# A change to a kernel

A Trainium2 kernel in raw Bass. Each change is traced through the code before it is run; then its result is given, and at the end why.

## The inputs

From the reference program:

~~~python
D_MODEL = 1024
BATCH = 1
SEQ = 256
DEPTH = 1
CTX_LEN = 256
GRID_W = 64
D_MIX = D_MODEL
RW_WIDTH = D_MIX // 2
RW_HEAD = 64
RW_HEADS = RW_WIDTH // RW_HEAD
DECAY_LORA = 64
AAA_LORA = 64
MLA_WIDTH = D_MIX - RW_WIDTH
MLA_HEADS = 8
QK_NOPE = 64
QK_ROPE = 32
QK_DIM = QK_NOPE + QK_ROPE
V_HEAD = MLA_WIDTH // MLA_HEADS
Q_LORA = 384
KV_LORA = 256
AXIS_DIM = QK_ROPE // 2
ROPE_THETA = 10000.0
Q_BLOCK = 128
NORM_EPS = 1e-6
LNX_EPS = 64e-5
ATTN_SCALE = QK_DIM ** -0.5
N_SHIFT = 3 * RW_WIDTH + 2 * DECAY_LORA + 2 * AAA_LORA
MLA_LAT = Q_LORA + KV_LORA + QK_ROPE
D_IN = N_SHIFT + RW_WIDTH + MLA_LAT + MLA_WIDTH
SPLITS = (N_SHIFT, N_SHIFT + RW_WIDTH, N_SHIFT + RW_WIDTH + MLA_LAT)
DEPTH_2 = 2
CHUNK = 64
N_META = 16
N_HEADS = 8
N_KV_HEADS = 2
HEAD_DIM = 128
KV_GROUP = N_HEADS // N_KV_HEADS
ATTN_WIDTH = N_HEADS * HEAD_DIM
IDX_HEADS = 8
IDX_DIM = 64
TOPK_MAX = 256
Q_BLOCK_2 = 64
RNN_WIDTH = D_MODEL
RNN_BLOCKS = 8
RNN_BLOCK_DIM = RNN_WIDTH // RNN_BLOCKS
def setup_inputs(seed=0):
    out = dict(first_inputs(seed))
    for name, value in second_inputs(seed + 1).items():
        if name != "x":
            out[name + "_2"] = value
    return out
def setup_inputs(seed=0):
    import zlib
    import numpy as np
    out = dict(_drawn_inputs(seed))
    spreads = {}
    factors = {'rw_w2': 7.85,
     'rw_a0': 3.393,
     'rw_kk': 3.256,
     'rw_ka': 3.158,
     'rw_lnx_g': 2.97,
     'rw_lnx_b': 4.525,
     'mla_q_norm_g': 8.0,
     'mla_kv_norm_g': 5.397,
     'mix_norm_g_2': 2.793,
     'q_norm_g_2': 8.0,
     'k_norm_g_2': 8.0,
     'rnn_ba_2': 8.0,
     'rnn_bx_2': 8.0,
     'conv_dw_b_2': 4.258,
     'conv_ln_g_2': 6.856,
     'conv_ln_b_2': 6.216,
     'ffn_norm_g_2': 4.344}
    for name, (base, spread) in spreads.items():
        noise = np.random.default_rng([zlib.crc32(name.encode()), seed]).standard_normal(out[name].shape)
        drawn = base * np.exp(spread * noise) if base else spread * noise
        out[name] = jnp.asarray(drawn.astype(out[name].dtype))
    for name, factor in factors.items():
        out[name] = (out[name] * factor).astype(out[name].dtype)
    return out
~~~

## The kernel

This version passes the check below. Parts that the changes do not touch are left out, as marked.

~~~python
from contextlib import ExitStack
import numpy as np
import concourse.bass as bass
from concourse import mybir
F32 = mybir.dt.float32
ALU = mybir.AluOpType
ACT = mybir.ActivationFunctionType
AX_X = mybir.AxisListType.X
P = 128
D = 1024
KD = D // P
TX = 256
T1 = 2 * TX
META = 16
# ... lines 15 to 17 left out
CH = 64
NCH = T1 // CH
# ... lines 20 to 44 left out
def key_tiles(t):
    return [(at, min(n, KEYS[t] - at)) for at, n in KT if at < KEYS[t]]
# ... lines 47 to 57 left out
def place(spec, name):
    at = 0
    for known, n in spec:
        if known == name:
            return at, n
        at += n
    raise KeyError(name)
def over(ap, n):
    return ap.unsqueeze(1).broadcast_to((ap.shape[0], n, ap.shape[1]))
def along(ap, n):
    return ap.unsqueeze(2).broadcast_to((ap.shape[0], ap.shape[1], n))
def build(nc, x_h, const0_h, const1_h, const2_h, param1_h, param2_h, meta_h, w1_h, w2_h, out_h):
    with ExitStack() as ctx:
        def sb(name, shape):
            return ctx.enter_context(nc.sbuf_tensor(name, shape, F32))
        def sem(name):
            return ctx.enter_context(nc.semaphore(name))
        PS = ctx.enter_context(nc.psum_tensor("PS", [P, 8, 512], F32))
        ring = sb("ring", [P, RING, SLOT])
# ... lines 77 to 80 left out
        H = sb("H", [P, KD, T2])
# ... lines 82 to 89 left out
        def cut(base, *shape):
            n = int(np.prod(shape))
            assert base + n <= ARENA, (base, n)
            return shaped(arena[:, base:base + n], *shape)
# ... lines 94 to 97 left out
        def const(buffer, spec, name, *shape):
            at, n = place(spec, name)
            return shaped(buffer[:, at:at + n], *(shape or (n,)))
        ident, ones = const(c0, CONST0, "ident"), const(c0, CONST0, "ones")
        def level_mask(d, l):
            i = 6 * d + l
            return H[:, i // 4, META + CH * (i % 4):META + CH * (i % 4) + CH]
        eye = H[:, 3, META:META + CH]
        blk, perm32 = const(cst, CONST1, "blk"), const(cst, CONST1, "perm32")
        mcos, msin = const(cst, CONST1, "mcos"), const(cst, CONST1, "msin")
        mask, lev = const(cst, CONST1, "mask", 2, 128), const(cst, CONST1, "lev", 6, CH)
# ... lines 109 to 126 left out
        BKF = cut(16640, 2, 4, NCH, 2, CH)
        low = cut(23808, 1024)
        KSS, KSC = cut(16640, 4, T1), cut(18688, 4, T1)
        YF = cut(30976, 2, 4, TX)
        USH = cut(30976, 4, T1)
        DT, GATES = cut(33024, 2, 4, 512), (cut(37120, 4, T1), cut(28928, 4, T1))
        WDIAG = cut(28928, 2, 4, P)
        TA, TB = (cut(33024 + i * 2048, 4, T1) for i in range(2))
        QM, KM, VM = cut(24832, 8, TX), cut(26880, 8, T1), cut(30976, 4, 512)
        PTM, PM, MT1 = cut(37120, 2, 4, TX), cut(10496, 4, 512), cut(10496, 3, 512)
        LSQ, LSK = cut(28928, 3, TX), cut(29696, 2, T1)
        lent = ring[:, :, :].rearrange("p a b -> p (a b)")
        def lend(i, *shape):
# ... lines 140 to 146 stand in the diff
        AR, EX = [cut(at, 2, 4, 2, CH) for at in (14592, 37120, 10496)], cut(7936, 2, 4, CH)
        SC, MOD, G1 = small(0, KD, 2), small(16, 24, 2), small(64, KD, 2)
        C0, KA1, PC = small(80, 14), small(96, 4), small(100, 2, 4, NCH)
        EPSN = small(252, 2)
        FM = small(168, KD)
        MNEG, MSUM, MRS = small(204, 16), small(220, 16), small(236, 16)
        cosa, sina, cosi, sini = (const(cst, CONST2, n) for n in ("cosa", "sina", "cosi", "sini"))
        adm = const(cst, CONST2, "adm", 3, T2)
        q2 = [{n: const(par2[:, l, :], PARAM2, n) for n, _ in PARAM2} for l in range(LAYERS)]
        conv_w = [const(par2[:, l, :], PARAM2, "conv_w", KD, 4) for l in range(LAYERS)]
        dw_w = [const(par2[:, l, :], PARAM2, "dw_w", KD, 31) for l in range(LAYERS)]
        NT = cut(0, KD, T2)
# ... lines 159 to 192 left out
        consts_in, consts1_in, params_in, x_in = (
            sem("consts_in"), sem("consts1_in"), sem("params_in"), sem("x_in"))
        slot_in = [sem(f"slot_in{i}") for i in range(RING)]
        tile_made, tile_kept = sem("tile_made"), sem("tile_kept")
        lora_in = sem("lora_in")
        c_sig, c_silu = sem("c_sig"), sem("c_silu")
        sq_ready, sums_ready, root_ready, mod_made = (
            sem("sq_ready"), sem("sums_ready"), sem("root_ready"), sem("mod_made"))
        h_ready = sem("h_ready")
        lat_sq, lat_sums, lat_root, lat_normed = (
            sem("lat_sq"), sem("lat_sums"), sem("lat_root"), sem("lat_normed"))
        mq_made, mq_kept, mk_made, mk_kept, mv_made, mv_kept = (
            sem("mq_made"), sem("mq_kept"), sem("mk_made"), sem("mk_kept"), sem("mv_made"), sem("mv_kept"))
        swap_made, roped = sem("swap_made"), sem("roped")
        ms_made, ms_max, ms_exp, mp_ready, mpt_made, mpt_kept, mo_made, mo_kept = (
            sem("ms_made"), sem("ms_max"), sem("ms_exp"), sem("mp_ready"), sem("mpt_made"),
            sem("mpt_kept"), sem("mo_made"), sem("mo_kept"))
        shifted, tanh_ready, bias_ready, lora_made, lora_kept = (
            sem("shifted"), sem("tanh_ready"), sem("bias_ready"), sem("lora_made"), sem("lora_kept"))
        dir_ready, gates_scaled = sem("dir_ready"), sem("gates_scaled")
        kk_sq, kk_sums, kk_var, kk_root = sem("kk_sq"), sem("kk_sums"), sem("kk_var"), sem("kk_root")
        pool_keys = sem("pool_keys")
        keys_ready, bon_in, bon_sums = sem("keys_ready"), sem("bon_in"), sem("bon_sums")
        steps_over, vt_made, vt_kept = sem("steps_over"), sem("vt_made"), sem("vt_kept")
# ... lines 217 to 223 stand in the diff
        SPENT = 2 * list(SCAN_COUNTS.values())
        pn_in, pn_mean, pn_sq, pn_var, pn_root, rw_ready = (
            sem("pn_in"), sem("pn_mean"), sem("pn_sq"), sem("pn_var"), sem("pn_root"), sem("rw_ready"))
        x1_made, x1_kept = sem("x1_made"), sem("x1_kept")
        fn_sq, fn_sums, fn_root = sem("fn_sq"), sem("fn_sums"), sem("fn_root")
        def weights(n, *shape):
            return shaped(ring[:, n % RING, 0:int(np.prod(shape))], *shape)
        def slot_wait(pe, n):
            pe.wait_ge(slot_in[n % RING], 16 * (n // RING + 1))
        def halves(h):
            return slice(64 * h, 64 * h + 64)
        def by_chunk(ap):
            return ap.rearrange("p c (n t) -> p (c n) t", t=CH)
# ... lines 237 to 241 left out
        for i in range(14):
            WIN_TILES.append((P, T1, USH[:, i % 4, :], ACT.Copy))
        for i in range(4):
            WIN_TILES.append((P, TX, REST[:, i, :], ACT.Silu))
        for i in range(3):
            WIN_TILES.append((P, TX, REST[:, 4 + i, :], ACT.Copy))
        for i in range(2):
            WIN_TILES.append((P, T1, KVL[:, i, :], ACT.Copy))
        WIN_TILES.append((32, T1, KVL[64:96, 2, :], ACT.Copy))
        for i in range(4):
            WIN_TILES.append((P, TX, REST[:, 7 + i, :], ACT.Silu))
        def keep_mla(act, j):
# ... lines 254 to 257 left out
            nc.scalar.activation(PTM[:, h % 2, :, P * t:P * t + P],
                                 PS[:, 6 + j % 2, :].rearrange("p (s q) -> p s q", s=4),
                                 ACT.Copy).then_inc(mpt_kept, 1)
        def mla_product(pe, h):
# ... lines 262 to 264 left out
            else:
                pe.wait_ge(SCAN[h]["exps_made"], 1)
            for s in range(4):
                last = nc.tensor.matmul(PS[halves(h % 2), h % 2, 0:TX], VM[:, s, 64 * h:64 * h + 64],
                                        PTM[:, h % 2, s, :], start=s == 0, stop=s == 3)
            last.then_inc(mo_made, 1)
        def mla_out(dve, h):
            dve.wait_ge(mo_made, h + 1)
            o = REST[halves(h % 2), 7 + h // 2, :]
            nc.vector.tensor_tensor(o, o, PS[halves(h % 2), h % 2, 0:TX], ALU.mult).then_inc(mo_kept, 1)
        KSQ, RSK = cut(30136, 2, T2), cut(30680, 2, T2)
        consts2_in, params2_in, fm_ready, fn_added, mix_in, h_made = (
            sem("consts2_in"), sem("params2_in"), sem("fm_ready"), sem("fn_added"), sem("mix_in"), sem("h_made"))
        out_in = sem("out_in")
# ... lines 279 to 285 left out
        L = dict(zip(LAYER_COUNTS, zeroed))
# ... lines 287 to 298 left out
        def slot_free(sp, n):
            if n < WIN:
                sp.wait_ge(tile_made, n + 1)
            elif n < UQ:
                sp.wait_ge(tile_made, WIN + 2 * (n - WIN) + 2)
            elif n < WO1:
                sp.wait_ge(mv_made, 4)
            elif n < R1:
                sp.wait_ge(x1_made, 2 * (n - WO1) + 2)
            else:
# ... lines 309 to 318 left out
                elif FF_S <= i < DN_S:
                    sp.wait_ge(L["up_made"], B["up_made"] + 2 * ((i - FF_S) // 2) + 2)
                elif i >= DN_S:
# ... lines 322 to 330 left out
        def tensor_layers(pe, l):
# ... lines 332 to 372 left out
            for i in range(8):
# ... lines 374 to 379 left out
                if 2 <= i < 6:
# ... lines 381 to 387 left out
                    for j in range(4):
                        h = 4 * g + j
                        last = mm(PS[:, 4 + j, nk], QIb[halves(h % 2), h // 2, META + P * t:META + P * t + P],
                                  KIb[halves(h % 2), nk], start=True, stop=True)
# ... lines 392 to 399 left out
            for i in range(4):
                if i == 3:
                    pe.wait_ge(L["qk_read"], B["qk_read"] + 3)
                    pe.wait_ge(L["kept"], B["kept"] + V_M + 2)
                    for t, (at, n) in enumerate(KT):
                        for g in range(2):
                            last = nc.tensor.transpose(PS[0:n, 4 + t, P * g:P * g + P], VR[:, g, at:at + n], ident)
# ... lines 407 to 427 left out
            R = rounds(l)
            each = 12 // len(R)
            for r, (t, g) in enumerate(R):
# ... lines 431 to 437 left out
                project(GT_S + each * r, GT_M + 2 * each * r, NQ)
                pe.wait_ge(L["prob"], B["prob"] + r + 1)
                for j in range(4):
                    for s, (at, n) in enumerate(key_tiles(t)):
                        last = nc.tensor.transpose(PS[0:n, 4 + j, P * s:P * s + rows], SB[0:rows, j, at:at + n],
                                                   ident[0:rows, 0:rows])
                last.then_inc(L["pt_made"], 1)
                for i in range(1, each):
                    project(GT_S + each * r + i, GT_M + 2 * (each * r + i), NQ)
# ... lines 447 to 522 left out
        def scalar_layers(act, l):
# ... lines 524 to 552 left out
            for i in range(4):
                keep(QI_M + i, QIb[:, i, NQ], ACT.Copy)
            def swap_halves(out, src, n):
                for lo in range(0, src.shape[0], 2 * n):
                    a(out[lo:lo + n], src[lo + n:lo + 2 * n], ACT.Copy, scale=-1.0)
                    last = a(out[lo + n:lo + 2 * n], src[lo:lo + n], ACT.Copy)
                return last
            act.wait_ge(L["made"], B["made"] + KI_M + 1)
            a(WT, PS[64:72, KI_M % 4, NW], ACT.Copy)
            for h in range(2):
                last = a(KIb[halves(h), :], PS[0:64, KI_M % 4, NW], ACT.Copy)
# ... lines 564 to 567 left out
            for i in range(8):
                if i == 1:
                    act.wait_ge(L["wi_made"], B["wi_made"] + 1)
                    a(WI.rearrange("p t h -> p (t h)"), PS[:, 4, 0:16], ACT.Copy).then_inc(L["wi_kept"], 1)
# ... lines 572 to 577 left out
                for f in range(2):
                    m = CV_M + 2 * i + f
                    c = 2 * (i // 2) + f
                    if i % 2 == 0:
                        keep(m, CVA[:, c, 30:], ACT.Copy, nw=NW)
                    else:
                        keep(m, CVG[:, c, :], ACT.Sigmoid, nw=NW)
            for i in range(8):
                keep(Q_M + i, Qb[:, i, NQ], ACT.Copy)
            for i in range(2):
                keep(K_M + i, Kb[:, i, :], ACT.Copy, nw=NW)
# ... lines 589 to 592 left out
            for i in range(2):
                keep(V_M + i, VR[:, i, :], ACT.Copy, nw=NW)
            for i in range(8):
                if i == 7:
                    for t, (_, rows) in enumerate(KT):
                        act.wait_ge(L["v_turned"], B["v_turned"] + t + 1)
                        a(Vb[0:rows, t, :], PS[0:rows, 4 + t, 0:256], ACT.Copy).then_inc(L["v_kept"], 1)
                keep(XR_M + i, XR[:, i, 3:], ACT.Copy, nw=NW)
# ... lines 601 to 628 left out
            R = rounds(l)
            each = 2 * (12 // len(R))
            for r, (t, g) in enumerate(R):
# ... lines 632 to 640 left out
                for i in range(2):
                    keep(GT_M + each * r + i, GT[:, each * r + i, NQ], ACT.Sigmoid)
                act.wait_ge(L["pt_made"], B["pt_made"] + r + 1)
                for j in range(4):
                    h = 4 * g + j
                    whole = sum(n == P for _, n in key_tiles(t))
                    if whole:
                        last = a(PT[:, 0:whole, h, first:first + rows],
                                 PS[:, 4 + j, 0:P * whole].rearrange("p (s q) -> p s q", q=P), ACT.Copy)
                    for s, (_, n) in enumerate(key_tiles(t)):
                        if n < P:
                            last = a(PT[0:n, s, h, first:first + rows], PS[0:n, 4 + j, P * s:P * s + rows], ACT.Copy)
# ... lines 653 to 660 left out
                for i in range(2, each):
                    keep(GT_M + each * r + i, GT[:, each * r + i, NQ], ACT.Sigmoid)
            for h in range(8):
                act.wait_ge(L["o_made"], B["o_made"] + h + 1)
                a(AT[:, h, NQ], PS[:, 4 + h % 4, NQ], ACT.Copy).then_inc(L["o_kept"], 1)
# ... lines 666 to 694 left out
        def vector_layers(dve, l):
# ... lines 696 to 769 left out
            tt(RL[:, :, NQ], RL[:, :, NQ], over(SINR[:, NQ], 4), ALU.mult)
            tt(QIb[:, :, NQ], QIb[:, :, NQ], over(COSR[:, NQ], 4), ALU.mult)
# ... lines 772 to 817 left out
            for b in range(3):
# ... lines 819 to 822 left out
                tt(TQ[:, 0:n, nw], TQ[:, 0:n, nw], over(sina[:, nw], n), ALU.mult)
                tt(to, to, over(cosa[:, nw], n), ALU.mult)
# ... lines 825 to 851 left out
            R = rounds(l)
            conv_until = (68, 80, 86, 90, 92, 94, 106, 124) if len(R) == 6 else (68, 80, 88, 92, 98, 124)
            conv_work(*conv_until[0:2])
            for r, (t, g) in enumerate(R):
# ... lines 856 to 862 left out
                stt(s, PS[0:rows, 4:8, 0:nk], ATT_SCALE, over(bias, 4), ALU.mult, ALU.add)
                dr()
                v.tensor_reduce(NM[0:rows], s, axis=AX_X, op=ALU.max, negate=True).then_inc(L["max"], 1)
                at, to = conv_until[r + 1:r + 3]
                conv_work(at, min(at + 2, to))
# ... lines 868 to 871 left out
                conv_work(min(at + 2, to), to)
                if len(R) == 6:
                    if r == 1:
                        rnn_inputs()
                    elif r in (2, 3):
                        rnn_scan(4 * (r - 2), 4 * (r - 1))
                elif r == 0:
                    rnn_inputs()
                elif r in (1, 2):
# ... lines 881 to 883 left out
        def vector_branches(dve, l):
# ... lines 885 to 889 left out
            for i in range(32):
                b, f = divmod(i, 8)
                if i == 4:
                    dve.wait_ge(L["conv_sum"], B["conv_sum"] + 1)
                    stt(CVG[:, :, NQ], over(PS[:, 4, NQ], 8), -1.0 / D, CVG[:, :, NQ], ALU.mult, ALU.add
# ... lines 895 to 898 left out
                if i == 9:
                    dve.wait_ge(L["conv_root"], B["conv_root"] + 1)
                    tt(CVG[:, :, NQ], CVG[:, :, NQ], over(TQ[:, 0, NQ], 8), ALU.mult).then_inc(L["conv_normed"], 1)
# ... lines 902 to 905 left out
                elif b < 3:
# ... lines 907 to 935 left out
        def heads(c):
            return slice(CH * c, CH * c + CH)
        def scan_values(pe):
            for n in range(NCH):
                for c in range(4):
                    for h in range(2):
                        last = nc.tensor.matmul(PS[halves(1 - h), 4 + n // 2, 256 * (n % 2) + CH * c:256 * (n % 2) + CH * c + CH],
                                                SH[halves(h), 8 + c, CH * n:CH * n + CH], ident[halves(h), halves(h)],
# ... lines 944 to 946 left out
        def chunk_sums(pe, n, banks):
            for q in range(4):
                for d in range(2):
                    c = chunk_at(d, n)
                    t = halves(c % 2)
                    last = nc.tensor.matmul(PS[:, banks[d], P * q:P * q + P], DT[t, d, c // 2, P * q:P * q + P], mask[t, d, :],
                                            start=True, stop=True)
                    if q == 3:
                        last.then_inc(SCAN[d]["sums_made"], 1)
        def chunk_exps(act, n, d, bank):
            S = SCAN[d]
            act.wait_ge(S["sums_made"], n + 1)
            sums = PS[:, bank, :].rearrange("p (c s t) -> p c s t", c=4, s=2)
            nc.scalar.activation(PC[:, d, :, chunk_at(d, n)], sums[:, :, 1, CH - 1 if d == 0 else 0], ACT.Exp, scale=-DECAY)
            nc.scalar.activation(AR[n % 3][:, d].rearrange("p c s t -> p (c s t)"), PS[:, bank, :], ACT.Exp, scale=-DECAY)
            nc.scalar.activation(EX[:, d], sums[:, :, 1, :], ACT.Exp, scale=DECAY).then_inc(S["exps_made"], 1)
        def prepare(dve, n, d):
            v, S, c = nc.vector, SCAN[d], chunk_at(d, n)
            dve.wait_ge(S["exps_made"], n + 1)
            ar = AR[n % 3][:, d]
            v.scalar_tensor_tensor(ar[:, :, 0, :], ar[:, :, 0, :], -1.0,
                                   KK[:, c // 4:8:2, CH * (c % 4):CH * (c % 4) + CH], ALU.mult, ALU.mult)
            v.tensor_tensor(ar[:, :, 1, :], ar[:, :, 1, :], SH[:, 0:4, heads(c)], ALU.mult).then_inc(S["prepared"], 1)
        GROWN = (1, 0)
        def columns(w, l, s):
            return w.rearrange("p (a s b) -> p a s b", s=2, b=1 << l)[:, :, s, :]
# ... lines 973 to 980 stand in the diff
                pe.wait_ge(S["bk_ready"], n + 1)
                if n == 1:
                    pe.wait_ge(S["exps_made"], 2)
                elif n:
                    pe.wait_ge(S["u_kept"], n - 1)
                for q, h in each:
                    a, b, o = AR[n % 3][halves(h), d, q, 0, :], BKF[halves(h), d, q, c, h, :], halves(h)
                    mm(PS[o, 4 * d + 2, heads(q)], a, b, start=True, stop=True)
                    last = mm(PS[o, 4 * d + 2, heads(4 + q)], b, a, start=True, stop=True)
                last.then_inc(S["a_made"], 1)
            def key_products(n):
                w = P if n >= 4 else CH
                for S in SCAN:
                    pe.wait_ge(S["prepared"], n + 1)
                    pe.wait_ge(S["bk_ready"], n + 1)
                    if n >= 2:
                        pe.wait_ge(S["s_kept"], n - 1)
                for q, h in each:
                    for d in range(2):
                        c, o = chunk_at(d, n), halves(h)
                        last = mm(PS[halves(1 - h), 4 * d + 3, w * q:w * q + w], BKF[o, d, q, c, 1 - h, :],
                                  AR[n % 3][o, d, q, :, :].rearrange("p s t -> p (s t)")[:, 0:w], start=True, stop=True)
                        if (q, h) == (3, 1):
                            last.then_inc(SCAN[d]["b_made"], 1)
            def turn(n, d):
                S, c = SCAN[d], chunk_at(d, n)
                if n < NCH - 1:
                    pe.wait_ge(S["a_kept"], n + 2)
                    pe.wait_ge(S["first_masked"], n + 2)
                else:
                    pe.wait_ge(S["u_kept"], n)
                for q in range(4):
# ... lines 1013 to 1067 stand in the diff
                    pe.wait_ge(S["b_kept"], min(m + 2, NCH))
                    if m:
                        pe.wait_ge(S["s_kept"], m)
                last = mm(PS[halves(h), 4 * d + 3, heads(q)], MKA[o, m % 2, d, q, :], VT[o, chunk_at(d, m), q, :],
                          start=q == 0, stop=m == 0 and q == 3)
                if (q, h) == (3, 1):
                    last.then_inc(S["v_made"], 1)
            def state_part(m, d, q, h):
                S = SCAN[d]
                if (q, h) == (0, 0):
                    pe.wait_ge(S["v_made"], m + 1)
                last = mm(PS[halves(h), 4 * d + 3, heads(q)], AR[m % 3][halves(h), d, q, 0, :],
                          ST[halves(h), m % 2, d, q, :], start=False, stop=q == 3)
                if (q, h) == (3, 1):
                    last.then_inc(S["rh_made"], 1)
# ... lines 1083 to 1089 stand in the diff
                          AR[n % 3][halves(h), d, q, 1, :], start=True, stop=True)
                if (q, h) == (3, 1):
                    last.then_inc(S["r_made"], 1)
            def right_sides(n):
                m = n - 1
                for q, h in each:
                    if m >= 0:
                        value(m, 0, q, h)
                    if 4 <= n < NCH:
                        output_product(n, 1, q, h)
                for q, h in each:
                    if m >= 0:
# ... lines 1102 to 1104 left out
                for q, h in each:
# ... lines 1106 to 1109 left out
            def solve(m, d):
                S, par = SCAN[d], m % 2
                pe.wait_ge(S["t_kept"], m + 1)
                pe.wait_ge(S["exps_made"], min(m + 3, NCH))
                pe.wait_ge(S["zf_ready"], m + 1)
                pe.wait_ge(S["rh_kept"], m + 1)
                for q, h in each:
                    last = mm(PS[halves(h), 4 * d + 2, heads(q)], ZW[halves(h), par, d, 0, q, :], RH[halves(h), d, q, :],
# ... lines 1118 to 1120 left out
                    if m < NCH - 1:
                        o = halves(1 - h)
                        last = mm(PS[halves(h), 4 * d + 3, heads(4 + q)], BKN[o, par, d, q, heads(h)],
                                  VT[o, chunk_at(d, m), q, :], start=q == 0, stop=False)
                        if (q, h) == (3, 1):
                            last.then_inc(S["sv_made"], 1)
            def state_step(m, d):
                S = SCAN[d]
                pe.wait_ge(S["sv_made"], m + 1)
                pe.wait_ge(S["u_kept"], m + 1)
                for q, h in each:
                    last = mm(PS[halves(h), 4 * d + 3, heads(4 + q)], BKN[halves(h), m % 2, d, q, heads(h)],
                              US[halves(h), d, q, :], start=False, stop=q == 3)
                last.then_inc(S["s_made"], 1)
# ... lines 1135 to 1141 stand in the diff
                if (q, h) == (3, 1):
                    last.then_inc(S["yv_made"], 1)
            def output(m, d, q, h):
                S, par, o = SCAN[d], m % 2, halves(h)
                if (q, h) == (0, 0):
                    pe.wait_ge(S["yv_made"], m - 3)
                    pe.wait_ge(S["u_kept"], m + 1)
                out = PS[o, 4 * d + 1, heads(4 + q)]
                mm(out, ST[o, par, d, q, :], AR[m % 3][o, d, q, 1, :], start=False, stop=False)
                last = mm(out, US[o, d, q, :], MRB[o, par, d, q, :], start=False, stop=q == 3)
                if (q, h) == (3, 1):
                    last.then_inc(S["y_made"], 1)
            def outputs(m):
                for q, h in each:
                    output_value(m, 0, q, h)
                for q, h in each:
                    output_value(m, 1, q, h)
                    output(m, 0, q, h)
            for d in range(2):
                first_products(0, d)
            key_products(0)
# ... lines 1163 to 1170 stand in the diff
                                pe.wait_ge(SCAN[d]["t_kept"], n)
                        chunk_sums(pe, n + 1, (2, 6))
                    if l == 2 and m >= 0:
                        solve(m, 0)
                    if l == 3 and 0 <= m < NCH - 1:
                        for d in range(2):
                            state_step(m, d)
                    if l == 4 and n < NCH - 1:
                        key_products(n + 1)
# ... lines 1180 to 1186 stand in the diff
                        solve(m, 1)
                    if l in (3, 4) and n < NCH - 1:
                        first_products(n + 1, l - 3)
                    if l == 5 and n < NCH:
                        turn(n, 1)
                    if l == 5 and m >= 4:
                        outputs(m)
                        for q, h in each:
                            output(m, 1, q, h)
        def scalar_scan(act):
            a = nc.scalar.activation
            def q4(bank):
                return bank.rearrange("p (q x) -> p q x", q=4)
            def keep_first(n, d):
                S = SCAN[d]
                act.wait_ge(S["a_made"], n + 1)
                if n:
                    act.wait_ge(S["xl_ready"], 5 * n)
                a(AS[:, d], q4(PS[:, 4 * d + 2, 0:256]), ACT.Copy).then_inc(S["a_kept"], 1)
# ... lines 1206 to 1213 stand in the diff
                a(RH[:, d], q4(PS[:, 4 * d + 3, 0:256]), ACT.Copy).then_inc(S["rh_kept"], 1)
            def keep_solved(m, d):
                S = SCAN[d]
                act.wait_ge(S["u_made"], m + 1)
                a(US[:, d], q4(PS[:, 4 * d + 2, 0:256]), ACT.Copy).then_inc(S["u_kept"], 1)
            def keep_turned(n, d):
                S = SCAN[d]
                act.wait_ge(S["t_made"], n + 1)
                if n >= 2:
                    act.wait_ge(S["s_made"], n - 1)
                a(BKN[:, n % 2, d], q4(PS[:, 4 * d + 2, :]), ACT.Copy).then_inc(S["t_kept"], 1)
            for d in range(2):
                keep_first(0, d)
            for n in range(NCH + 1):
                m = n - 1
                for l in range(1, 6):
# ... lines 1230 to 1250 left out
                    if l == 5 and m >= 4:
                        for d in range(2):
                            S, c = SCAN[d], chunk_at(d, m)
                            act.wait_ge(S["y_made"], m - 3)
                            a(YF[:, d, :, heads(c - 4)], q4(PS[:, 4 * d + 1, 256:512]), ACT.Copy).then_inc(S["y_kept"], 1)
        def pool_scan(pool):
            tt = nc.gpsimd.tensor_tensor
            def scale_keys(n, d):
                S, c = SCAN[d], chunk_at(d, n)
                pool.wait_ge(S["exps_made"], n + 1)
                bk = BKF[:, d, :, c, :, :]
                tt(bk, bk, EX[:, d].unsqueeze(2).broadcast_to((P, 4, 2, CH)), ALU.mult).then_inc(S["bk_ready"], 1)
            for d in range(2):
                scale_keys(0, d)
            for n in range(NCH):
                m = n - 1
                for l in range(1, 6):
                    for d in range(2):
                        S = SCAN[d]
                        if l == 1:
                            pool.wait_ge(S["a_kept"], n + 1)
                        if n:
                            pool.wait_ge(S["p_made"], 5 * (n - 1) + l)
                        tt(XL[:, l - 1, d], AS[:, d], over(level_mask(d, l), 4), ALU.mult).then_inc(S["xl_ready"], 1)
                    if l == 2 and 1 <= m < NCH - 1:
                        for d in range(2):
                            S, c = SCAN[d], chunk_at(d, m)
                            pool.wait_ge(S["s_kept"], m)
                            tt(SP[:, d], ST[:, m % 2, d], along(PC[:, d, :, c], CH), ALU.mult).then_inc(S["sp_ready"], 1)
                if n < NCH - 1:
                    for d in range(2):
                        scale_keys(n + 1, d)
        def vector_scan(dve):
            v = nc.vector
            tt, dr = v.tensor_tensor, v.drain
            def q4(bank):
# ... lines 1287 to 1309 stand in the diff
                if n >= 2:
                    dve.wait_ge(S["v_made"], n - 1)
                last = tt(MKA[:, n % 2, d], part(PS[:, 4 * d + 3, :], n, 0), over(mask[:, d, 0:CH], 4), ALU.mult)
                if n >= 4:
                    if n >= 6:
                        dve.wait_ge(S["y_made"], n - 5)
                    last = tt(MRK[:, n % 2, d], part(PS[:, 4 * d + 3, :], n, 1), over(mask[:, d, CH:P], 4), ALU.mult)
                last.then_inc(S["b_kept"], 1)
            def grown(n, l, d):
                S = SCAN[d]
                dve.wait_ge(S["dz_made"], 5 * n + l)
# ... lines 1321 to 1332 stand in the diff
                tt(MRB[:, n % 2, d], q4(PS[:, 4 * d + 1, 256:512]), over(mask[:, d, CH:P], 4), ALU.mult
                   ).then_inc(S["r_kept"], 1)
            def state(m, d):
                S, c = SCAN[d], chunk_at(d, m)
                dve.wait_ge(S["s_made"], m + 1)
                if 1 <= m:
                    dve.wait_ge(S["sp_ready"], m)
                for q in range(4):
                    made, end, to = PS[:, 4 * d + 3, heads(4 + q)], PC[:, d, q, c:c + 1], ST[:, (m + 1) % 2, d, q, :]
                    if m:
                        last = v.scalar_tensor_tensor(to, made, end, SP[:, d, q, :], ALU.mult, ALU.add)
                    else:
# ... lines 1345 to 1391 stand in the diff
        def _(sp):
            sp.dma_start(par[:, 0:total(PARAM1)], param1_h).then_inc(params_in, 16)
            sp.dma_start(c0[:, :], const0_h).then_inc(consts_in, 16)
            for n in range(R1):
                if n >= RING:
                    slot_free(sp, n - RING)
                if n == WO1:
                    sp.wait_ge(steps_over, 4)
                sp.dma_start(ring[:, n % RING, :], w1_h[STREAM[n]]).then_inc(slot_in[n % RING], 16)
                if n == WIN + 1:
                    sp.dma_start(low, w1_h[LORA, :, 0:1024]).then_inc(lora_in, 16)
# ... lines 1403 to 1413 left out
        def _(pe):
            mm = nc.tensor.matmul
            pe.wait_ge(consts_in, 16)
            def decay_products(d):
                for t in range(4):
                    mm(PS[:, 4 + t, :], SH[halves(d), 12, P * t:P * t + P], low[halves(d), 0:512],
# ... lines 1420 to 1423 left out
            def gate_products(d):
                for c in range(4):
                    last = mm(PS[:, 4 + c, :], low[halves(d), 512 + P * c:512 + P * c + P],
                              SH[halves(d), 13, :], start=True, stop=True)
# ... lines 1428 to 1534 left out
            for i in range(19):
                if i < 16:
# ... lines 1537 to 1539 left out
                    elif i >= 2:
# ... lines 1541 to 1592 left out
        def _(act):
# ... lines 1594 to 1602 left out
            for n in range(12):
                act.wait_ge(tile_made, n + 1)
                a(ROWS[0:2, 256 * n:256 * n + 256], PS[0:2, n % 4, 0:256], ACT.Copy).then_inc(tile_kept, 1)
# ... lines 1606 to 1661 left out
            for h in range(8):
                act.wait_ge(mq_made, h + 1)
                a(QM[0:96, h, :], PS[0:96, h % 4, 0:TX], ACT.Copy).then_inc(mq_kept, 1)
            for h in range(8):
                act.wait_ge(mk_made, h + 1)
                a(KM[0:64, h, :], PS[0:64, h % 4, :], ACT.Copy).then_inc(mk_kept, 1)
            for t in range(4):
                act.wait_ge(mv_made, t + 1)
                a(VM[:, t, :], PS[:, t, :], ACT.Copy).then_inc(mv_kept, 1)
            for i in range(NCH // 2):
                act.wait_ge(vt_made, i + 1)
                a(VT[:, 2 * i:2 * i + 2].rearrange("p n c i -> p (n c i)"), PS[:, 4 + i, :], ACT.Copy).then_inc(vt_kept, 1)
# ... lines 1674 to 1687 left out
            inverse_root(TA[:, :, 0:TX], PS[:, 4:8, 0:TX], CH, 1, pn_root)
# ... lines 1689 to 1698 left out
        def _(pool):
            g = nc.gpsimd
            pool.wait_ge(consts1_in, 16)
            for d in range(2):
                for l in range(6):
                    g.tensor_tensor(level_mask(d, l), lev[:, l, :], mask[:, 1 - d, 0:CH], ALU.mult)
            pool.wait_ge(consts_in, 16)
            g.tensor_tensor(eye, ident[:, 0:CH], ident[:, CH:P], ALU.add)
            g.drain()
            pool.wait_ge(dir_ready, 1)
            for d in range(2):
                pool.wait_ge(lora_kept, 3 + d)
                for h in range(2):
                    o = halves(h)
                    g.tensor_tensor(slots_of(BKF[o, d], h).rearrange("p (b n) t -> p b n t", n=4),
                                    KK[o].rearrange("p b (n t) -> p b n t", t=CH),
                                    two(GATES[d])[o].rearrange("p b (n t) -> p b n t", t=CH), ALU.mult)
# ... lines 1716 to 1718 left out
            for h in range(2):
                o = halves(h)
                g.tensor_tensor(KDS[o].rearrange("p c (n t) -> p c n t", t=CH), BKF[o, 0, :, 4:8, 1 - h, :],
# ... lines 1722 to 1730 left out
        def _(dve):
# ... lines 1732 to 1747 left out
            tt(SQ1, XT, over(rs, KD), ALU.mult)
# ... lines 1749 to 1787 left out
            for d in range(2):
                dve.wait_ge(gates_scaled, d + 1)
                for h in range(2):
                    o = halves(h)
# ... lines 1792 to 1807 left out
            v.tensor_copy(KM[r, :, :], over(KVL[r, 2, :], 8))
            dve.wait_ge(swap_made, 2)
            for i in range(4):
                q, part = QM[r, 2 * i:2 * i + 2, :], MT1[r, i % 2, :].rearrange("p (h t) -> p h t", h=2)
                tt(part, PS[r, 4 + i, :].rearrange("p (h t) -> p h t", h=2), over(msin[r], 2), ALU.mult)
                tt(q, q, over(mcos[r], 2), ALU.mult)
# ... lines 1814 to 1844 left out
            stt(y, PS[:, 4:8, 0:TX], -1.0 / CH, y, ALU.mult, ALU.add)
# ... lines 1846 to 1868 left out
def layout_constants():
# ... lines 1870 to 1878 left out
    t = {"ident": np.eye(P), "ones": np.ones((P, P))}
# ... lines 1880 to 1892 left out
    t["restart"] = np.tile(np.arange(T1) % CH != 0, (P, 1))
# ... lines 1894 to 1905 left out
def columns(a):
    a = np.asarray(a)
    return a.reshape(-1, P).T
# ... lines 1909 to 1914 left out
def layout_first(v):
    par = {"norm_g": columns(v["norm_g"]), "ada_b": columns(v["ada_b"]),
           "c": np.stack([v["c"][0].reshape(KD, P), v["c_ctx"].reshape(KD, P)], 1).reshape(16, P).T,
           "mu": columns(v["shift_mu"]), "w0": columns(v["rw_w0"]), "a0": columns(v["rw_a0"]),
           "kk": columns(v["rw_kk"]), "ka": columns(v["rw_ka"]), "rk": columns(v["rw_rk"]),
           "lnx_g": columns(v["rw_lnx_g"]), "lnx_b": columns(v["rw_lnx_b"]), "q_g": columns(v["mla_q_norm_g"]),
           "kv_g": columns(v["mla_kv_norm_g"]), "final_g": columns(v["final_g"])}
# ... lines 1922 to 1930 left out
def layout_layer(v, l):
    g = lambda n: v[n + "_2"][l]
    par = {"mix_g": columns(g("mix_norm_g")), "q_g": columns(g("q_norm_g")), "k_g": columns(g("k_norm_g")),
           "conv_w": g("rnn_conv_w").reshape(4, KD, P).transpose(2, 1, 0).reshape(P, 32),
           "conv_b": columns(g("rnn_conv_b")), "ba": columns(g("rnn_ba")), "bx": columns(g("rnn_bx")),
           "lam": columns(g("rnn_lambda")),
           "dw_w": g("conv_dw_w").reshape(31, KD, P).transpose(2, 1, 0).reshape(P, 248),
           "dw_b": columns(g("conv_dw_b")), "ln_g": columns(g("conv_ln_g")), "ln_b": columns(g("conv_ln_b")),
           "ffn_g": columns(g("ffn_norm_g"))}
    w = g("w_in")
    at = np.cumsum([0, 1024, 256, 256, 512, 64, 8, 1024, 1024, 2048, 3072])
    q, k, vv, qi, ki, wi, xr, yg, cv, gt = (w[:, a:b] for a, b in zip(at[:-1], at[1:]))
# ... lines 1943 to 1975 left out
~~~

## The check

Each version is built for the chip and then run in the instruction-level simulator with its race detector on. The run must end, and the outputs must be finite and agree with the reference within bounds. A version can fail by a data race, a semaphore race, a deadlock, NaN or inf, wrong values, a read of memory that it has not written, or a refusal by the build. The simulator fills memory that was never written with NaN and refuses most reads of bytes that still belong to an earlier tile.

## Change 1, to the kernel above

~~~diff
--- before.py
+++ after.py
@@ -140,7 +140,7 @@
             return shaped(lent[:, 512 * i:512 * i + int(np.prod(shape))], *shape)
         VT, XL = lend(0, NCH, 4, CH), lend(4, 5, 2, 4, CH)
         ZW, AS = lend(9, 2, 2, 2, 4, CH), lend(13, 2, 4, CH)
-        P1 = [lend(14, 2, 4, CH)] + [cut(at, 2, 4, CH) for at in (11520, 12032, 38144, 38656)]
+        P1 = lend(14, 2, 2 * CH)
         RH, BKN = lend(15, 2, 4, CH), cut(24832, 2, 2, 4, 128)
         MKA, MRB, MRK = cut(26880, 2, 2, 4, CH), cut(27904, 2, 2, 4, CH), cut(28928, 2, 2, 4, CH)
         ST, US, SP = cut(29952, 2, 2, 4, CH), cut(6912, 2, 4, CH), cut(7424, 2, 4, CH)
@@ -217,7 +217,7 @@
         zeroed = [sem(f"zeroed{i}") for i in range(68)]
         SCAN_COUNTS = dict(
             a_made=NCH, a_kept=NCH, first_masked=NCH, first_ready=NCH, b_made=NCH, b_kept=NCH, t_made=NCH, t_kept=NCH, xl_ready=5 * NCH, z_ready=4 * NCH,
-            p_made=5 * NCH, p_kept=5 * NCH, dz_made=5 * NCH, dw_made=4 * NCH, w_ready=4 * NCH, bk_ready=NCH, v_made=NCH, rh_made=NCH - 1, rh_kept=NCH, yv_made=NCH // 2,
+            p_made=5 * NCH, p_kept=5 * NCH, dz_made=5 * NCH, first_turned=NCH, w_ready=4 * NCH, bk_ready=NCH, v_made=NCH, rh_made=NCH - 1, rh_kept=NCH, yv_made=NCH // 2,
             u_made=NCH, u_kept=NCH, sv_made=NCH - 1, s_made=NCH - 1, s_kept=NCH - 1, sp_ready=NCH - 2, y_made=NCH // 2,
             y_kept=NCH // 2, r_made=NCH // 2, r_kept=NCH // 2, zf_ready=NCH, sums_made=NCH, exps_made=NCH, prepared=NCH)
         SCAN = [dict(zip(SCAN_COUNTS, zeroed[d * len(SCAN_COUNTS):])) for d in range(2)]
@@ -973,8 +973,6 @@
         def tensor_scan(pe):
             mm = nc.tensor.matmul
             each = [(q, h) for q in range(4) for h in range(2)]
-            def home(d, h):
-                return halves(h if d == 0 else 1 - h)
             def first_products(n, d):
                 S, c = SCAN[d], chunk_at(d, n)
                 pe.wait_ge(S["prepared"], n + 1)
@@ -1013,55 +1011,30 @@
                     last = nc.tensor.transpose(PS[:, 4 * d + 2, P * q:P * q + P],
                                                BKF[:, d, q, c, :, :].rearrange("p s t -> p (s t)"), ident)
                 last.then_inc(S["t_made"], 1)
-            def level(n, l, d, q, h):
+            def level(n, l, d):
                 S = SCAN[d]
-                if (q, h) == (0, 0):
-                    pe.wait_ge(S["xl_ready"], 5 * n + l)
-                    if l > 1:
-                        pe.wait_ge(S["z_ready"], 4 * n + l - 1)
-                    else:
-                        pe.wait_ge(S["first_ready"], n + 1)
-                        if n:
-                            pe.wait_ge(S["zf_ready"], n)
-                last = mm(PS[home(d, h), 4 * d, 32 * q:32 * q + 32], XL[halves(h), l - 1, d, q, :],
-                          columns(ZW[halves(h), n % 2, d, 0, q, :], l, GROWN[d]), start=True, stop=True)
-                if (q, h) == (3, 1):
-                    last.then_inc(S["p_made"], 1)
-            def grow(n, l, d, q, h):
-                S, o = SCAN[d], home(d, h)
-                if (q, h) == (0, 0):
-                    pe.wait_ge(S["p_kept"], 5 * n + l)
+                pe.wait_ge(S["xl_ready"], 5 * n + l)
+                if l > 1:
+                    pe.wait_ge(S["z_ready"], 4 * n + l - 1)
+                else:
+                    pe.wait_ge(S["first_ready"], n + 1)
+                    if n:
+                        pe.wait_ge(S["zf_ready"], n)
+                for q, h in each:
+                    last = mm(PS[halves(h), 4 * d, 32 * q:32 * q + 32], XL[halves(h), l - 1, d, q, :],
+                              columns(ZW[halves(h), n % 2, d, 0, q, :], l, GROWN[d]), start=True, stop=True)
+                last.then_inc(S["p_made"], 1)
+            def grow(n, l, d):
+                S = SCAN[d]
+                pe.wait_ge(S["p_kept"], 5 * n + l)
+                if l > 1:
                     pe.wait_ge(S["w_ready"], 4 * n + l - 1)
-                last = mm(PS[halves(h), 4 * d, 256 + 32 * q:288 + 32 * q], ZW[o, n % 2, d, 1, q, :],
-                          columns(P1[l - 1][o, d, q, :], l, GROWN[d]), start=True, stop=True)
-                if (q, h) == (3, 1):
-                    last.then_inc(S["dz_made"], 1)
-            def grow_turned(n, l, d):
-                S = SCAN[d]
-                if l == 1 and n >= 6:
-                    pe.wait_ge(S["y_kept"], n - 5)
-                if l == 2 - d and n >= 4:
-                    pe.wait_ge(S["r_kept"], n - 3)
+                else:
+                    pe.wait_ge(S["first_turned"], n + 1)
                 for q, h in each:
-                    o = home(d, h)
-                    last = mm(PS[o, 4 * d + 1, 32 * q:32 * q + 32], P1[l - 1][o, d, q, :],
-                              columns(ZW[o, n % 2, d, 1, q, :], l, 1 - GROWN[d]), start=True, stop=True)
-                last.then_inc(S["dw_made"], 1)
-            def front(n, l):
-                behind = (n, l - 1) if l > 1 else (n - 1, 5)
-                for q, h in each:
-                    if n < NCH:
-                        level(n, l, 0, q, h)
-                    if behind[0] >= 0:
-                        grow(*behind, 1, q, h)
-                if behind[1] < 5:
-                    grow_turned(*behind, 1)
-            def back(n, l):
-                for q, h in each:
-                    level(n, l, 1, q, h)
-                    grow(n, l, 0, q, h)
-                if l < 5:
-                    grow_turned(n, l, 0)
+                    last = mm(PS[halves(h), 4 * d, 256 + 32 * q:288 + 32 * q], ZW[halves(h), n % 2, d, 1, q, :],
+                              P1[halves(h), d, 32 * q:32 * q + 32], start=True, stop=True)
+                last.then_inc(S["dz_made"], 1)
             def value(m, d, q, h):
                 o, S = halves(1 - h), SCAN[d]
                 if (q, h) == (0, 0):
@@ -1083,7 +1056,6 @@
             def output_product(n, d, q, h):
                 S, c = SCAN[d], chunk_at(d, n)
                 if (q, h) == (0, 0):
-                    pe.wait_ge(S["w_ready"], 4 * n + 1 - d)
                     if n >= 6:
                         pe.wait_ge(S["y_kept"], n - 5)
                 last = mm(PS[halves(h), 4 * d + 1, heads(4 + q)], BKF[halves(h), d, q, c, h, :],
@@ -1135,7 +1107,6 @@
             def output_value(m, d, q, h):
                 S, o = SCAN[d], halves(1 - h)
                 if (q, h) == (0, 0):
-                    pe.wait_ge(S["w_ready"], 4 * min(m + 2, NCH))
                     pe.wait_ge(S["r_kept"], min(m - 2, NCH // 2))
                 last = mm(PS[halves(h), 4 * d + 1, heads(4 + q)], VT[o, chunk_at(d, m), q, :], MRK[o, m % 2, d, q, :],
                           start=q == 0, stop=False)
@@ -1163,8 +1134,9 @@
             for n in range(NCH + 1):
                 m = n - 1
                 for l in range(1, 6):
-                    if n < NCH or l == 1:
-                        front(n, l)
+                    if n < NCH:
+                        for d in range(2):
+                            level(n, l, d)
                     if l == 1 and n < NCH - 1:
                         if n:
                             for d in range(2):
@@ -1180,7 +1152,8 @@
                     if l == 5 and n < NCH:
                         turn(n, 0)
                     if n < NCH:
-                        back(n, l)
+                        for d in range(2):
+                            grow(n, l, d)
                     if l == 1:
                         right_sides(n)
                     if l == 2 and m >= 0:
@@ -1206,8 +1179,7 @@
             def keep_product(n, l, d):
                 S = SCAN[d]
                 act.wait_ge(S["p_made"], 5 * n + l)
-                p = columns(P1[l - 1][:, d].rearrange("p q t -> p (q t)"), l, GROWN[d])
-                a(p, PS[:, 4 * d, 0:128].rearrange("p (a b) -> p a b", b=1 << l), ACT.Copy).then_inc(S["p_kept"], 1)
+                a(P1[:, d], PS[:, 4 * d, 0:128], ACT.Copy).then_inc(S["p_kept"], 1)
             def keep_right_side(m, d):
                 S = SCAN[d]
                 act.wait_ge(S["rh_made"] if m else S["v_made"], m if m else 1)
@@ -1287,23 +1259,22 @@
                 return bank.rearrange("p (q x) -> p q x", q=4)
             def part(bank, n, s):
                 return q4(bank[:, 0:512 if n >= 4 else 256])[:, :, CH * s:CH * s + CH]
-            def first_masks(n, d):
+            def turned(n, d, k):
+                S = SCAN[d]
+                dve.wait_ge(S["z_ready"] if k else S["first_ready"], 4 * n + k if k else n + 1)
+                z, w = (ZW[:, n % 2, d, i].rearrange("p q t -> p (q t)") for i in range(2))
+                v.transpose(w, z).then_inc(S["w_ready"] if k else S["first_turned"], 1)
+            def first_mask(n, d):
                 S = SCAN[d]
                 dve.wait_ge(S["a_kept"], n + 1)
                 if n >= 2:
                     dve.wait_ge(S["u_made"], n - 1)
-                tt(ZW[:, n % 2, d, 0], q4(PS[:, 4 * d + 2, 256:512]), over(level_mask(1 - d, 0), 4), ALU.mult)
-                if d == 0:
-                    last = tt(ZW[:, n % 2, d, 1], q4(PS[:, 4 * d + 2, 0:256]), over(level_mask(d, 0), 4), ALU.mult)
-                else:
-                    for h in range(2):
-                        o = halves(h)
-                        last = tt(ZW[halves(1 - h), n % 2, d, 1], q4(PS[o, 4 * d + 2, 0:256]),
-                                  over(level_mask(d, 0)[o], 4), ALU.mult)
-                last.then_inc(S["first_masked"], 1)
+                tt(ZW[:, n % 2, d, 0], q4(PS[:, 4 * d + 2, 256:512]), over(level_mask(1 - d, 0), 4), ALU.mult
+                   ).then_inc(S["first_masked"], 1)
             def first_inverse(n, d):
-                zw = ZW[:, n % 2, d].rearrange("p k q t -> p (k q) t")
-                tt(zw, zw, over(eye, 8), ALU.add).then_inc(SCAN[d]["first_ready"], 1)
+                S, z = SCAN[d], ZW[:, n % 2, d, 0]
+                dve.wait_ge(S["first_masked"], n + 1)
+                tt(z, z, over(eye, 4), ALU.add).then_inc(S["first_ready"], 1)
             def key_products(n, d):
                 S = SCAN[d]
                 dve.wait_ge(S["b_made"], n + 1)
@@ -1321,12 +1292,6 @@
                 z = columns(ZW[:, n % 2, d, 0].rearrange("p q t -> p (q t)"), l, GROWN[d])
                 dz = PS[:, 4 * d, 256:384].rearrange("p (a b) -> p a b", b=1 << l)
                 tt(z, z, dz, ALU.add).then_inc(S["z_ready"] if l < 5 else S["zf_ready"], 1)
-            def grown_turned(n, l, d):
-                S = SCAN[d]
-                dve.wait_ge(S["dw_made"], 4 * n + l)
-                w = columns(ZW[:, n % 2, d, 1].rearrange("p q t -> p (q t)"), l, 1 - GROWN[d])
-                dw = PS[:, 4 * d + 1, 0:128].rearrange("p (a b) -> p a b", b=1 << l)
-                tt(w, w, dw, ALU.add).then_inc(S["w_ready"], 1)
             def output_part(n, d):
                 S = SCAN[d]
                 dve.wait_ge(S["r_made"], n - 3)
@@ -1345,47 +1310,38 @@
                         last = v.tensor_scalar(to, made, end, None, ALU.mult)
                 last.then_inc(S["s_kept"], 1)
             for d in range(2):
-                for l in range(1, 5):
-                    v.memset(columns(P1[l - 1][:, d].rearrange("p q t -> p (q t)"), l, 1 - GROWN[d]), 0.0)
-            for d in range(2):
-                first_masks(0, d)
-            dr()
+                first_mask(0, d)
             for d in range(2):
                 first_inverse(0, d)
+            for d in range(2):
+                turned(0, d, 0)
             for d in range(2):
                 key_products(0, d)
             for n in range(NCH + 1):
                 m = n - 1
                 for l in range(1, 6):
-                    if l > 1 and n < NCH:
-                        grown(n, l - 1, 1)
-                        grown_turned(n, l - 1, 1)
-                    elif l == 1 and n:
-                        grown(n - 1, 5, 1)
                     if l == 3 and 0 <= m < NCH - 1:
                         for d in range(2):
                             state(m, d)
                     if l == 5 and n < NCH - 1:
-                        first_masks(n + 1, 1)
                         key_products(n + 1, 0)
                     if n < NCH:
-                        grown(n, l, 0)
+                        for d in range(2):
+                            grown(n, l, d)
                         if l < 5:
-                            grown_turned(n, l, 0)
+                            for d in range(2):
+                                turned(n, d, l)
                     if l == 1 and 4 <= n < NCH:
-                        for d in range(2):
+                        for d in (1, 0):
                             output_part(n, d)
                     if l == 2 and n < NCH - 1:
                         for d in range(2):
                             prepare(dve, n + 1, d)
-                    if l == 3 and n < NCH - 1:
-                        first_masks(n + 1, 0)
-                    if l == 4 and n < NCH - 1:
-                        dr()
-                        first_inverse(n + 1, 0)
+                    if l in (3, 4) and n < NCH - 1:
+                        first_mask(n + 1, l - 3)
+                        first_inverse(n + 1, l - 3)
+                        turned(n + 1, l - 3, 0)
                     if l == 5 and n < NCH - 1:
-                        dr()
-                        first_inverse(n + 1, 1)
                         key_products(n + 1, 1)
         block = ctx.enter_context(nc.Block())
         @block.sync
~~~

### Trace

1. The diff, in order.
 - `P1` becomes one tile `lend(14, 2, 2 * CH)`, [128, 2, 128], instead of five.
 - In `SCAN_COUNTS`, `dw_made=4*NCH` becomes `first_turned=NCH`.
 - `home` goes.
 - `level` and `grow` loop over (q, h) for each d. They use bank 4d (0:128 and 256:384) at `halves(h)`. `grow_turned`, `front` and `back` go.
 - `output_product` and `output_value` lose their `w_ready` waits.
 - The PE loop calls `level` for both d, then `grow` for both d.
 - `keep_product` copies compactly.
 - On VectorE, `turned` (a transpose from ZW index 0 to index 1) replaces `grown_turned`. `first_mask` writes only index 0. The P1 memsets go and the loop is reordered.

2. Names, sizes and counts. `lend(14, ...)` covers 256 of the 512 floats that the old `lend(14, 2, 4, CH)` held. The key count of `SCAN_COUNTS` is unchanged, so the slices of `zeroed` still line up. `first_turned` rises once per n, 8 in all. `w_ready` rises for k = 1..4, 32 in all. `z_ready` is 32, and `zf_ready`, `first_masked` and `first_ready` are 8. `SPENT` matches every one.

3. Is a VectorE transpose right for a 64x64 head block? The Trainium skill's vector engine page says that it transposes 32x32 blocks independently, not across blocks. `turned` runs on [128, 256] for k = 0..4. At k = 0, Z is the level-0 mask plus `eye`, with 2-wide diagonal blocks. Growth at l widens the blocks to 2^(l+1), so after l = 4 they are 32 wide. The 32x32 blocks start at multiples of 32 in both dimensions and heads are 64 wide, so every nonzero lies in a diagonal 32 block; off-diagonal blocks are zeros. A blockwise transpose is therefore exactly Z^T. After l = 5, where 64-wide blocks appear, `if l < 5` skips `turned`, and `solve` reads index 0. The limit of the instruction is never crossed.

4. Algebra. `level` gives XL^T times the 32 grown columns of Z, for each q. P1 keeps those 32 columns at `32 * q`. `grow` computes W^T P1 = Z P1 into 256+32q. The old rhs was `columns(P1[l-1]..., l, GROWN[d])`, the same 32 columns in the same (a b) order, and `grown` adds `p (a b)` into `columns(..., GROWN[d])`. The old zero columns of P1 served only `grow_turned`, so the memsets are not missed. For d = 1 the old product and W sat in the opposite half; now XL, Z, W, P1 and both outputs all use `halves(h)`, and lhsT and rhs share partitions. The two h values write different quadrants of the bank.

5. Could the single P1 be overwritten while `grow` still reads it? `keep_product(n, l, d)` waits `p_made` 5n+l. `level(n, l, d)` waits `z_ready` 4n+l-1, raised by `grown(n, l-1, d)` after `dz_made` 5n+l-1. For n = 0, l = 2: `dz_made` 1, `z_ready` 1, `p_made` 2, then the write. For n = 3, l = 1: `zf_ready` 3 follows `dz_made` 15. Every overwrite is behind the previous `grow`.

6. W's writes and reads. `grow(0, 1)` waits `first_turned` 1; `grow(0, 2)` waits `w_ready` 1; `grow(7, 5)` waits `w_ready` 32. `turned(n, d, k)` first waits `z_ready` 4n+k (or `first_ready` n+1), which closes the read-after-write on VectorE without trusting FIFO order; the vector page warns that FIFO alone leaves such reads stale. Its overwrite of W follows `dz_made` 5n+k, waited on inside `grown`, so `grow(k)` has read W. `grown(l)` rewrites Z only after `dz_made` l, and that `grow` itself waited for the transpose that read Z. `first_inverse` waits `first_masked` before its in-place add.

7. Reuse of ZW parity. `first_mask(n+1, d)` waits `u_made` n, meaning `solve(n-1, d)` has finished its read. `turned(n+1, d, 0)` overwrites W of n-1, last read by `grow(n-1, 5)`, whose `dz_made` VectorE had already waited for.

8. Bank 4d. `grow` writes after `p_kept`, so the ScalarE read is over. The next `level` writes after `z_ready` or `zf_ready`, so the VectorE read is over. On bank 4d+2, `first_mask` reads after `a_kept`, and `turn` writes after `first_masked`.

9. The waits lost on bank 4d+1. The `w_ready` waits guarded columns 0:128, no longer used. The removed `r_kept` wait also separated `output_part(4)` from `output_product(5)`. At n = 5, `level(5, 1, d)` waits `zf_ready` 5, raised by `grown(4, 5, d)`, long after `output_part(4)` on the FIFO VectorE queue, with many semaphore round trips between. For n = 6 and 7, `output_product` itself waits `y_kept` n-5, and `output_value(5)` waits `r_kept` 3. At m = 4, `output_value` waits `r_kept` 2. At m = 7, PE has passed `solve(7)`, whose `rh_kept` 8 comes from ScalarE after its copy of y for 6. No unguarded overlap appears.

10. Deadlock through the new order, n = 0. PE: levels 0 and 1, `chunk_sums(1)`, grows. These need XL, `first_ready`, `p_kept` and `first_turned`, all raised before VectorE's first `grown`. At l = 3 VectorE waits `a_kept` 2, and PE issues `first_products(1, 0)` after grow 3; the same holds for d = 1 at l = 4. At l = 5, `turn(0, 0)` needs `first_masked` 2, already raised. `key_products(1, 0)` needs `b_made` from PE at l = 4.

11. Middle trip, n = 5. At l = 1, `right_sides` comes after both grows, and VectorE reaches `output_part` after both `grown`. At l = 3 `state_step` lies before grow 3, matching `state` before `grown(5, 3)`. `solve(4, 0)` and `solve(4, 1)` come at l = 2, so `u_made` 5 for `first_mask(6)` arrives. Last trip, n = 8: no level or grow; `solve(7)` needs `zf_ready` 8, already given at n = 7, l = 5.

12. ScalarE's loop order (1230 to 1250) is left out. It would stall if a copy of something issued after `grow` stood between the d = 0 and d = 1 `keep_product` of one l. Products issued between level and grow (`solve(m, 0)`, `turn(n, 0)`) remain before both grows, so copies of those between the two are harmless. This stays unseen.

13. Operand legality. The transpose is SBUF to SBUF, fp32, with 128 and 256 both multiples of 32. The Trainium skill does not say that fp32 is barred. Index 1 of ZW is fully written before `grow`, so no NaN is read.

14. Weighing. Nothing certain or possible was found to fail in printed lines. The riskiest new access is `turned`'s blockwise transpose read by `grow(n, 5)`; `if l < 5` together with 32-wide blocks makes it exact, and `w_ready` 4n+4 orders it. The residual risk is the hidden ScalarE order and the builder's view of the transpose. The forecast is that the version will pass.

Verdict before the run: it passes the check (chance of passing: 84 in 100).

### Result

The version passed the check. It also gave the right result on a Trainium2 chip.

## Why change 1 passed

A near version failed with a data race:

~~~text
RaceCondition: Single-core race (core 0)
READ(ring) without proper synchronization with prior op WRITE(ring) which is DVE instruction #214, but this READ is only synchronized with DVE instructions through #213.
Prior Instruction I-10571 : DVE StreamTranspose wait:S[zeroed9]>=4 out=[dt.float32@ring_set+4864:[[8192, 128], [1, 256]]] in=[dt.float32@ring_set+4608:[[8192, 128], [1, 256]]]  update:S[zeroed13]++1
[cut]
~~~

From that version to this one:

~~~diff
--- before.py
+++ after.py
@@ -215,8 +215,8 @@
         keys_ready, bon_in, bon_sums = sem("keys_ready"), sem("bon_in"), sem("bon_sums")
         steps_over, vt_made, vt_kept = sem("steps_over"), sem("vt_made"), sem("vt_kept")
-        zeroed = [sem(f"zeroed{i}") for i in range(66)]
+        zeroed = [sem(f"zeroed{i}") for i in range(68)]
         SCAN_COUNTS = dict(
             a_made=NCH, a_kept=NCH, first_masked=NCH, first_ready=NCH, b_made=NCH, b_kept=NCH, t_made=NCH, t_kept=NCH, xl_ready=5 * NCH, z_ready=4 * NCH,
-            p_made=5 * NCH, p_kept=5 * NCH, dz_made=5 * NCH, w_ready=5 * NCH, bk_ready=NCH, v_made=NCH, rh_made=NCH - 1, rh_kept=NCH, yv_made=NCH // 2,
+            p_made=5 * NCH, p_kept=5 * NCH, dz_made=5 * NCH, first_turned=NCH, w_ready=4 * NCH, bk_ready=NCH, v_made=NCH, rh_made=NCH - 1, rh_kept=NCH, yv_made=NCH // 2,
             u_made=NCH, u_kept=NCH, sv_made=NCH - 1, s_made=NCH - 1, s_kept=NCH - 1, sp_ready=NCH - 2, y_made=NCH // 2,
             y_kept=NCH // 2, r_made=NCH // 2, r_kept=NCH // 2, zf_ready=NCH, sums_made=NCH, exps_made=NCH, prepared=NCH)
@@ -1028,5 +1028,8 @@
                 S = SCAN[d]
                 pe.wait_ge(S["p_kept"], 5 * n + l)
-                pe.wait_ge(S["w_ready"], 5 * n + l)
+                if l > 1:
+                    pe.wait_ge(S["w_ready"], 4 * n + l - 1)
+                else:
+                    pe.wait_ge(S["first_turned"], n + 1)
                 for q, h in each:
                     last = mm(PS[halves(h), 4 * d, 256 + 32 * q:288 + 32 * q], ZW[halves(h), n % 2, d, 1, q, :],
@@ -1261,5 +1264,5 @@
                 dve.wait_ge(S["z_ready"] if k else S["first_ready"], 4 * n + k if k else n + 1)
                 z, w = (ZW[:, n % 2, d, i].rearrange("p q t -> p (q t)") for i in range(2))
-                v.transpose(w, z).then_inc(S["w_ready"], 1)
+                v.transpose(w, z).then_inc(S["w_ready"] if k else S["first_turned"], 1)
             def first_mask(n, d):
                 S = SCAN[d]
~~~

The weak place is the wait of `grow(n, 5, 0)` for the last transposed W of its chunk. VectorE issues the next chunk's first transpose early. At l == 3, `turned(n + 1, l - 3, 0)` runs for d = 0, one trip before `turned(n, 0, 4)` at l == 4.

The near version counted both in `w_ready`. For n = 0, d = 0 the increments were k = 0 to 3 giving 1 to 4, then chunk 1's k = 0 giving 5, and only then `turned(0, 0, 4)` giving 6. `grow(0, 5, 0)` waited for 5, so the wrong transpose could release it. The message agrees. The unordered write waits `zeroed9` >= 4 (`z_ready`, d = 0), goes from ring 4608 to 4864 (Z to W, parity 0) and increments `zeroed13`, which is `w_ready`. The message does not name the reader; it is likely `grow(0, 5, 0)`. For d = 1 chunk 1's transpose comes after `turned(0, 1, 4)`, so 5 was right there.

Here `then_inc(S["w_ready"] if k else S["first_turned"], 1)` keeps the early transpose out of `w_ready`. Value 4n + 4 can only mean `turned(n, d, 4)`. The deciding rule, from the code and message, is that a count proves a producer only if it cannot be reached before that producer's increment.

The trace in hindsight. The forecast was right. Step 6 decided it, with `grow(0, 1)` on `first_turned` 1 and `grow(7, 5)` on `w_ready` 32, and step 14 named `w_ready` 4n+4 as the guard of the riskiest read. Neither step set out that `turned(n+1, 0, 0)` is issued before `turned(n, 0, 4)`. Step 12, and the end of step 9 on the y copy for 6, rested on left-out ScalarE lines. The simulator pass settles that no deadlock or reported race lay there for this build. The right result on the chip removes the doubt in step 13 over the fp32 transpose, and supports the blockwise argument of step 3.

To carry over. When a software-pipelined kernel signals two kinds of step on one semaphore, list the increments in the producer's issue order, including those issued early for the next chunk. Then check that each awaited value is reached by the intended write, for each direction separately.
